# A change to a kernel

A Trainium2 kernel in Tile. Each change is traced through the code before it is run; then its result is given, and at the end why.

## The inputs

From the reference program:

~~~python
D_MODEL = 1024
BATCH = 1
SEQ = 512
DEPTH = 2
HEAD_DIM = 64
N_HEADS = D_MODEL // HEAD_DIM
N_KV_HEADS = 4
GROUP = N_HEADS // N_KV_HEADS
HQ = N_HEADS * HEAD_DIM
HKV = N_KV_HEADS * HEAD_DIM
N_A_LAYERS = DEPTH // 2
N_B_LAYERS = DEPTH - N_A_LAYERS
SWA_WINDOW = 128
Q_BLOCK = 128
N_BRANCH = 3
CMP_LEN = 32
CMP_STRIDE = 16
CMP_HIDDEN = 256
SEL_BLOCK = 64
SEL_TOP = 8
SEL_FORCE_LOCAL = 2
SEL_CHUNK = 32
NSA_WINDOW = 512
NUM_BUCKETS = 32
MAX_DISTANCE = 128
EPS = 1e-6
NEG = -1e30
FORCE_BONUS = 1e6
A_IN = 2 * HQ + 2 * HKV
B_IN = HQ + N_BRANCH * N_HEADS + N_BRANCH * HQ
CHUNK = 64
ML_HEADS = 4
ML_HD = 256
ML_W = ML_HEADS * ML_HD
ML_CONV = 4
GLA_HEADS = 4
GLA_DK = 64
GLA_DV = 128
GLA_WK = GLA_HEADS * GLA_DK
GLA_W = GLA_HEADS * GLA_DV
GLA_RANK = 16
GLA_TAU = 16.0
DSA_HEADS = 4
DSA_HD = 128
DSA_W = DSA_HEADS * DSA_HD
IDX_HEADS = 8
IDX_DIM = 64
TOPK_MAX = 256
REL_BUCKETS = 32
REL_MAX_DIST = 128
D_MIX = ML_W + GLA_W + DSA_W
_drawn_inputs = setup_inputs
def setup_inputs(seed=0):
    out = dict(first_inputs(seed))
    for name, value in second_inputs(seed + 1).items():
        if name != "x":
            out[name + "_2"] = value
    return out
def setup_inputs(seed=0):
    import zlib
    import numpy as np
    out = dict(_drawn_inputs(seed))
    spreads = {}
    factors = {'a_norm': 7.055,
     'a_q_gain': 8.0,
     'a_k_gain': 8.0,
     'kv_norm': 8.0,
     'kv_k_gain': 8.0,
     'cmp_k_pos': 8.0,
     'b_norm': 8.0,
     'b_q_gain': 8.0,
     'ml_conv_b_2': 200.0,
     'ml_b_i_2': 172.282,
     'ml_norm_g_2': 38.416,
     'gla_b_a_2': 64.0,
     'gla_norm_g_2': 56.776,
     'dsa_q_g_2': 64.0,
     'dsa_k_g_2': 64.0,
     'rel_bias_2': 200.0,
     'a_sink': 3.007,
     'cmp_v_pos': 8.0,
     'norm_g_2': 8.0,
     'ml_conv_w_2': 2.81,
     'ml_b_f_2': 2.989,
     'gla_w_a_2': 8.0}
    for name, (base, spread) in spreads.items():
        noise = np.random.default_rng([zlib.crc32(name.encode()), seed]).standard_normal(out[name].shape)
        drawn = base * np.exp(spread * noise) if base else spread * noise
        out[name] = jnp.asarray(drawn.astype(out[name].dtype))
    for name, factor in factors.items():
        out[name] = (out[name] * factor).astype(out[name].dtype)
    return out
~~~

## The kernel

This version passes the check below. Parts that the changes do not touch are left out, as marked.

~~~python
import math
from contextlib import ExitStack
import numpy as np
import concourse.bass as bass
import concourse.tile as tile
from concourse import bacc, mybir
from concourse._compat import with_exitstack
F32 = mybir.dt.float32
F32R = mybir.dt.float32r
I32 = mybir.dt.int32
AF = mybir.ActivationFunctionType
OP = mybir.AluOpType
# ... lines 13 to 16 left out
SEQ = 512
NT = 4
P = 128
NEG = -1e30
# ... lines 21 to 32 left out
def constants():
# ... lines 34 to 45 left out
    c["c_line_b"] = line(bucket_causal(dist), dist < 0, 31)
    c["c_line_d"] = line(bucket_both(-dist), np.zeros(384, bool), 15)
    q, k = np.meshgrid(np.arange(P), np.arange(-8, 8), indexing="ij")
    dc = (q - 16 * k - 31).T.reshape(-1)
    c["c_cmp"] = line(bucket_causal(dc), dc < 0, 31).reshape(33, 16, P)
    kk, qq = np.meshgrid(np.arange(P), np.arange(P), indexing="ij")
    c["c_tri"] = np.where(kk <= qq, 0.0, NEG).astype(np.float32)
# ... lines 53 to 60 left out
class Ctx:
    def __init__(s, ctx, tc, ia, oa):
        s.ctx, s.tc, s.nc, s.ia, s.oa = ctx, tc, tc.nc, ia, oa
# ... lines 64 to 68 left out
        s.tmpp = s.pool("tmp", 4)
        s.small = s.small_x = s.pool("small_x", 2)
        s.dram = ctx.enter_context(tc.tile_pool(name="dram", bufs=1, space=DRAM))
# ... lines 72 to 74 left out
        s.xhi = s.xp.tile([P, 8, SEQ], F32R, name="xhi")
        s.xlo = s.xp.tile([P, 8, SEQ], F32R, name="xlo")
# ... lines 77 to 79 left out
    def pool(s, name, bufs, **kw):
        return s.stack.enter_context(s.tc.tile_pool(name=name, bufs=bufs, reuse_waits="tile", **kw))
    def bank(s, tag, bufs):
        return s.ps.tile([P, 512], F32, name="b_" + tag, tag=tag, bufs=bufs)
    def banks(s, name, t, sc):
        s.PSB = {"g": 2, "t": t, "s": sc, "o": 1}
        s.ps = s.pool(name, 1, space=PSUM)
    def tmp(s, name):
        return s.tmpp.tile([P, 512], F32, name=name, tag="tmp")
# ... lines 89 to 91 left out
    def epage(s):
        return s.tmpp.tile([P, 512], F32, name="E", tag="E", bufs=s.EB)
# ... lines 94 to 103 left out
    def rstd(s, ss, n, width, tag, bufs=2):
        nc = s.nc
        v, h, t = [s.small.tile([P, n], F32, name=f"r{c}", tag=f"r{c}{n}") for c in "vht"]
        nc.vector.tensor_scalar(v, ss, 1.0 / width, EPS, op0=OP.mult, op1=OP.add)
        nc.vector.tensor_scalar(h, ss, -0.5 / width, -0.5 * EPS, op0=OP.mult, op1=OP.add)
        y = s.small.tile([P, n], F32, name="rr", tag=tag, bufs=bufs)
        nc.vector.tensor_scalar(y.bitcast(I32), v.bitcast(I32), -0.5, 1597463007.0, op0=OP.mult, op1=OP.add)
        for _ in range(3):
# ... lines 112 to 115 left out
                nc.vector.tensor_tensor(t, t, h, OP.mult)
            nc.vector.scalar_tensor_tensor(y, t, 1.5, y, op0=OP.add, op1=OP.mult)
        return y
    def bcast_row(s, pool, src, n, name, **kw):
        t = pool.tile([P, n], F32, name=name, **kw)
        s.nc.sync.dma_start(t, bass.AP(tensor=src.tensor, offset=src.offset, ap=[[0, P], [1, n]]))
        return t
    RAW, HI = 3, 5
    def w(s, key):
        if not s.pieces:
            s.prefetch(0, 1)
        while s.coming:
            s.coming.pop(0)[1]()
        name, w = s.pieces
        assert name == key, (name, key)
        n = sum(len(a) // (4 if a[0][2] <= 256 else 2) for a in w)
        s.gone, s.units = 0, s.next_units
        s.prefetch(n, -(-w[0][0][2] // P))
        w = [[(h, l) for h, l, _ in a] for a in w]
# ... lines 135 to 141 stand in the diff
            return
        name, args = s.plan.pop(0)
        s.pieces = name, [[] for _ in args]
        s.next_units = sum(-(-a[3] // P) * a[2] * 3 for a in args)
        free = lambda i: 0 if i < 0 else 1 - (1 - (i + 1) / max(held, 1)) / blocks
        i = 0
        for out, (segs, kt0, nkt, width, *gain) in zip(s.pieces[1], args):
            ku = 4 if width <= 256 else 2
            for u in range(0, nkt, ku):
                load, split = s.piece(out, segs, kt0, u, min(ku, nkt - u), ku, width, *gain)
                if i >= s.RAW:
                    s.coming.insert(-1, (s.coming[-2][0], load))
                else:
                    s.coming.insert(i, (0, load))
                s.coming.append((max(s.EARLY if held else 0, free(i - s.HI + held)), split))
                i += 1
        s.progress(0)
    def progress(s, n):
        s.gone += n
        if s.behind:
            work, every = s.behind
            s.behind_at += n
            while s.behind and s.behind_at >= every:
                s.behind_at -= every
                if next(work, None) is None:
                    s.behind = None
        while s.coming and s.gone >= s.coming[0][0] * s.units:
            s.coming.pop(0)[1]()
    def piece(s, out, segs, kt0, u, n, ku, width, gain=None):
        nc = s.nc
        c = slice(0, width)
        view = lambda t: t.rearrange("p a b -> p (a b)").rearrange("p (k c) -> p k c", k=ku)
        t = []
        def load():
            raw = view(s.wp.tile([P, 2, 512], F32, name="wraw", tag="wraw", bufs=s.RAW))
            t.append(raw)
            if sum(g[2] for g in segs) < width:
                nc.gpsimd.memset(raw[:, :n, c], 0.0)
            for src, col, w, at in segs:
                src2 = src[(kt0 + u) * P:(kt0 + u + n) * P, col:col + w].rearrange("(k p) c -> p k c", p=P)
                nc.sync.dma_start(raw[:, :n, at:at + w], src2)
# ... lines 183 to 189 stand in the diff
                    js = slice(j, j + max(1, h // 2))
                    nc.vector.tensor_tensor(lo[:, js, c], raw[:, js, c], hi[:, js, c].bitcast(F32), OP.subtract)
            else:
                g = gain[:, u:u + n]
                for j in range(n):
                    nc.scalar.activation(hi[:, j, c], raw[:, j, c], AF.Copy, scale=g[:, j:j + 1])
                for j in range(h):
                    nc.vector.scalar_tensor_tensor(lo[:, j, c], raw[:, j, c], g[:, j:j + 1], hi[:, j, c].bitcast(F32), op0=OP.mult, op1=OP.subtract)
                if h < n:
                    nc.gpsimd.tensor_tensor(raw[:, h:n, c], raw[:, h:n, c], g[:, h:, None].to_broadcast([P, n - h, width]), OP.mult)
            for j in range(h, n, max(1, n // 2)):
                js = slice(j, j + max(1, n // 2))
                nc.gpsimd.tensor_tensor(lo[:, js, c], raw[:, js, c], hi[:, js, c].bitcast(F32), OP.subtract)
            for j in range(n):
                out.append((hi[:, j], lo[:, j], width))
        return load, split
    def gemm_n_slices(s, wts, width, evac, lhs=None, toks=range(NT), tag="g"):
        nc = s.nc
        lhs = lhs or (lambda k, t: (s.xhi[:, k, t * P:(t + 1) * P], s.xlo[:, k, t * P:(t + 1) * P]))
        for t in toks:
            ps = s.bk(tag)
            n = len(wts)
            for k, (h, l) in enumerate(wts):
# ... lines 213 to 219 left out
                if k % 4 == 3 or k == n - 1:
                    yield 3 * (k % 4 + 1)
    def gemm_n(s, *args, **kw):
        for _ in s.gemm_n_slices(*args, **kw):
            pass
    def gemm_t_slices(s, wts, cols, evac, tag="g"):
        nc = s.nc
        for c in cols:
            ps = s.bk(tag)
            n = len(wts)
            for k, (h, l) in enumerate(wts):
# ... lines 231 to 236 left out
                if k % 4 == 3:
                    yield 12
    def x_rstd(s, t):
        nc = s.nc
        small, s.small = s.small, s.small_x
        ss = s.small.tile([P, 3], F32, name="ss1", tag="ss1")
        for h in range(2):
            sq = s.tmp("sq")
# ... lines 245 to 247 left out
        s.small = small
        return r
    rows = None
    def gain_rows(s, gain):
        rows = [s.epage() for _ in range(2)]
# ... lines 253 to 255 left out
    def norm_x(s, gain=None):
# ... lines 257 to 259 left out
        for t in range(NT):
            r = s.x_rstd(t)
            for h in range(2):
                xs = s.tmp("xs")
# ... lines 264 to 281 left out
        pt = s.bk("t")
# ... lines 283 to 285 left out
        pt = s.bk("t")
# ... lines 287 to 297 left out
    def toeplitz(s, table33, nh, line, name):
        nc = s.nc
        ln = s.epage()[:33, :384]
        nc.sync.dma_start(ln, s.ia[line])
        d = s.dram.tile([s.COPIES, nh, 384], F32, name=name)
        n = min(s.COPIES, P // nh)
        for c in range(0, s.COPIES, n):
            ps = s.bk("t")
            nc.tensor.matmul(ps[:n * nh, :384], table33[:, :n * nh], ln, start=True, stop=True)
            sb = s.epage()[:n * nh, :384]
            nc.vector.tensor_copy(sb, ps[:n * nh, :384])
            nc.sync.dma_start(d[c:c + n].rearrange("q h u -> (q h) u"), sb)
        return d
    def toeplitz_read(s, out, d, h0, nh):
        w = d.shape[1] * 384
        for h in range(nh):
            s.nc.sync.dma_start(out[:, h], bass.AP(tensor=d.tensor, offset=d.offset + (h0 + h) * 384 + 127,
                                                   ap=[[w - 16, 8], [w - 1, 16], [1, 256]]))
    def table33(s, src, nh, name):
        nc, n = s.nc, min(s.COPIES, P // nh)
        t = s.cst.tile([33, n * nh], F32, name=name)
        nc.sync.dma_start(t[:32, :nh], src)
# ... lines 320 to 337 stand in the diff
        th = s.tmp("th") if th is None else th
        nc.scalar.activation(th[:, :w], ps, AF.Tanh, scale=0.5)
        nc.vector.scalar_tensor_tensor(out, th[:, :w], 1.0, ps, op0=OP.add, op1=OP.mult)
    def sumsq(s, out, src, sq, nh, hd, eng=None):
        nc = s.nc
        sq = s.tmp("sq") if sq is None else sq
        if eng is nc.scalar:
            nc.scalar.activation(sq[:, :nh * hd], src, AF.Square)
        else:
            nc.gpsimd.tensor_tensor(sq[:, :nh * hd], src, src, OP.mult)
        nc.vector.tensor_reduce(out, sq[:, :nh * hd].rearrange("p (h d) -> p h d", d=hd), AX.X, OP.add)
    def q_group(s, wts, wk, out):
        nc = s.nc
        qr = [wk.tile([P, 256], F32, name="qr", tag="qr", bufs=6) for _ in range(NT)]
        qss = s.small.tile([P, NT, 4], F32, name="qss", bufs=2)
        sz = [wk.tile([P, 256], F32, name="sz", tag="sz", bufs=s.SZ) for _ in range(NT)]
        def ev(t, ps):
            nc.scalar.copy(qr[t], ps[:, :256])
            s.silu2(sz[t], ps[:, 256:])
            s.sumsq(qss[:, t], qr[t], None, 4, 64)
        yield from s.gemm_n_slices(wts, 512, ev)
# ... lines 359 to 368 left out
        pt = s.bk("t")
# ... lines 370 to 379 left out
        pt = s.bk("t")
# ... lines 381 to 391 left out
        pt = s.bk(bank)
# ... lines 393 to 403 left out
    def pipeline_slices(s, steps):
        n = len(steps)
        stages = s.STAGES
        for i in range(-2, n + 1):
            for d, f in stages:
                if 0 <= i + d < n:
                    getattr(steps[i + d], f)()
                    if f != "done":
                        yield steps[i + d].work / 3
    def weave(s, main, fill):
# ... lines 414 to 423 left out
        for f in fill:
            for _ in f:
                pass
    def pipeline(s, steps, fill):
# ... lines 428 to 445 left out
        for f in fill:
            for _ in f[3]:
# ... lines 448 to 466 left out
    def w_out_slices(s, ws, lhs):
        nc = s.nc
        for t in range(NT):
            for n in range(2):
                def ev(t, ps):
                    nc.vector.tensor_tensor(s.x[:, t, n * 512:(n + 1) * 512], s.x[:, t, n * 512:(n + 1) * 512], ps, OP.add)
                yield from s.gemm_n_slices(ws[n], 512, ev, lhs=lhs, toks=[t])
    def w_out(s, *args):
        for _ in s.w_out_slices(*args):
# ... lines 476 to 483 left out
def layer_a(s):
    nc, tc, ia = s.nc, s.tc, s.ia
    outer = s.stack
    with ExitStack() as st:
        s.stack = st
        s.banks("ps_a", 3, 2)
        s.small = s.pool("small_a", 6)
        lp = s.pool("a1", 1)
        wk = s.wk = s.pool("a2", 2)
        s.norm_x(ia["a_norm"][0])
        gq = s.bcast_row(lp, ia["a_q_gain"], 64, "gq")
        gk = s.bcast_row(lp, ia["a_k_gain"], 64, "gk")
        gqk = lp.tile([P, 64], F32, name="gqk")
        nc.vector.scalar_tensor_tensor(gqk, gq, 0.125, gk, op0=OP.mult, op1=OP.mult)
        sink = s.bcast_row(lp, ia["a_sink"], 16, "sink")
        nsink = lp.tile([P, 16], F32, name="nsink")
        nc.vector.tensor_scalar(nsink, sink, -1.0, None, op0=OP.mult)
        kT = lp.tile([P, 4, 2, SEQ], F32R, name="kT")
        v = lp.tile([P, NT, 256], F32, name="v")
        wts = s.w("kv")
        kr = [wk.tile([P, 256], F32, name="kr", tag="qr", bufs=6) for _ in range(NT)]
        kss = s.small.tile([P, NT, 4], F32, name="kss", tag="qss", bufs=2)
# ... lines 506 to 513 left out
        line = s.toeplitz(s.rel33, 16, "c_line_a", "line_a")
        s.load_gains()
        def project(g):
            wts = s.w(f"q{g}")
            out = []
            yield from s.q_group(wts, wk, out)
# ... lines 520 to 523 left out
        class Step:
# ... lines 525 to 531 left out
            def scores(self):
                g, n, k0, bias = self.g, self.n, self.k0, self.bias
                gs = slice(4 * g, 4 * g + 4)
                mx = s.small.tile([P, 4], F32, name="mx")
                nm = s.small.tile([P, 4], F32, name="nm")
                sm = s.small.tile([P, 4], F32, name="sm")
                self.rd = rd = s.small.tile([P, 4], F32, name="rd")
                self.E = E = [s.epage().rearrange("p (a n) -> p a n", a=2) for _ in range(2)]
                for pr in range(2):
# ... lines 541 to 546 left out
                    for a in range(2):
                        h = 2 * pr + a
                        nc.vector.tensor_tensor_reduce(E[pr][:, a, :n], Sv[:, a, :n], bias[:, h, 256 - n:], 1.0, -3e38, OP.add, OP.max, mx[:, h:h + 1])
# ... lines 550 to 563 left out
                    for a in range(2):
                        for b in range(nb):
                            nc.tensor.transpose(pt[:, (a * nb + b) * P:(a * nb + b + 1) * P], E[pr][:, a, b * P:(b + 1) * P], s.ident)
                    PT = s.ppage()
                    nc.vector.tensor_copy(PT[:, :2 * n], pt[:, :2 * n])
                    for a in range(2):
                        h = 2 * pr + a
                        for b in range(nb):
                            nc.tensor.matmul(po[:, h * 64:(h + 1) * 64], PT[:, (a * nb + b) * P:(a * nb + b + 1) * P],
                                             v[:, k0 // P + b, g * 64:(g + 1) * 64], start=b == 0, stop=b == nb - 1)
                self.og = og = s.opage()
                nc.vector.scalar_tensor_tensor(og.rearrange("p (h d) -> p h d", d=64), po.rearrange("p (h d) -> p h d", d=64), 0.5,
                                               self.rd[:, :, None].to_broadcast([P, 4, 64]), op0=OP.mult, op1=OP.mult)
                nc.gpsimd.tensor_tensor(og, og, self.sz[self.t], OP.mult)
            def done(self):
                if self.t == 0:
                    outs[self.g] = [wk.tile([P, 2, SEQ], F32R, name=f"oT{i}", bufs=3) for i in range(2)]
                s.to_T(self.og, outs[self.g], slice(self.t * P, (self.t + 1) * P))
        def out(g):
# ... lines 583 to 596 stand in the diff
def compress(s, wk, R, w1, w2, posT):
    nc = s.nc
    parts, wts = {}, {}
    for k in (0, 2, 8, 10, 4, 6, 12, 14):
        raw = s.ppage().rearrange("p (k c) -> p k c", k=2)
        nc.sync.dma_start(raw, w1[k * P:(k + 2) * P].rearrange("(k p) c -> p k c", p=P))
        for j in range(2):
            hl = s.tmpp.tile([P, 2, 256], F32R, name="w1s", tag="E", bufs=s.EB)
            nc.scalar.activation(hl[:, 0], raw[:, j], AF.Copy)
            nc.vector.tensor_tensor(hl[:, 1], raw[:, j], hl[:, 0].bitcast(F32), OP.subtract)
            wts[k + j] = hl[:, 0], hl[:, 1]
    for half in range(2):
        pt = s.bk("s")
        for j in range(4):
            nc.tensor.transpose(pt[:, j * P:(j + 1) * P], R[half][:, j * P:(j + 1) * P], s.ident)
        pt3 = pt.rearrange("p (j n) -> p j n", j=4)
        for k0, sh in ((0, 0), (8, 1)):
            kk = k0 + 4 * half
            uv = wk.tile([P, 2, 4, P], F32R, name="uv", tag="bias", bufs=2)
            for j in range(4):
# ... lines 617 to 633 left out
    pt = s.bk("s")
# ... lines 635 to 642 left out
    ia, gkv = s.ia, s.gains[:, :8]
# ... lines 644 to 652 left out
def layer_b(s):
    nc, tc, ia = s.nc, s.tc, s.ia
    outer = s.stack
    with ExitStack() as st:
        s.stack = st
        s.banks("ps_b", 3, 2)
        s.small = s.pool("small_b", 4)
        if not s.gains_known:
            s.load_gains()
        lp = s.pool("b1", 1)
        wk = s.pool("b2", 2)
        s.norm_x()
        gq = s.bcast_row(lp, ia["b_q_gain"], 64, "gq")
        gk = s.bcast_row(lp, ia["kv_k_gain"], 192, "gk")
        nc.vector.scalar_tensor_tensor(gk.rearrange("p (b d) -> p b d", d=64), gk.rearrange("p (b d) -> p b d", d=64), 0.125,
                                       gq[:, None, :].to_broadcast([P, 3, 64]), op0=OP.mult, op1=OP.mult)
        kvd = s.dram.tile([2, SEQ, 256], F32, name="kvd")
        kT = [lp.tile([P, 4, SEQ], F32R, name=f"kT{b}") for b in range(2)]
        v = [lp.tile([P, NT, 256], F32, name=f"v{b}") for b in range(2)]
        VBD = lp.tile([P, 4, 4, 64], F32, name="VBD")
        kcT = lp.tile([P, P], F32R, name="kcT")
        cb, line = s.cb, s.line_b
        gt = lp.tile([P, NT, 48], F32, name="gt")
# ... lines 676 to 678 left out
        pt = s.bk("t")
        nc.tensor.transpose(pt[:, :32], pos, s.ident[:32, :32])
        posT = lp.tile([P, 32], F32, name="posT")
        nc.vector.tensor_copy(posT, pt[:, :32])
        wts = s.w("kvc")
        def ev_c(t, ps):
            pg = s.tmp("kvc")
# ... lines 686 to 688 left out
        def rescale(t):
            ts = slice(t * P, (t + 1) * P)
            for k in range(0, 8, 4):
                ks = slice(k, k + 4)
                hi, lo = s.xhi[:, ks, ts], s.xlo[:, ks, ts]
                f = s.tmp("rescale").rearrange("p (k n) -> p k n", k=4)
# ... lines 695 to 698 left out
        def branch(b, after=None):
            wts = s.w(f"kv{b}")
            kr = [wk.tile([P, 256], F32, name="kr", tag="qr", bufs=6) for _ in range(NT)]
            kss = s.small.tile([P, NT, 4], F32, name="kss", tag="qss", bufs=2)
# ... lines 703 to 717 left out
        for b in range(2):
            R = [wk.tile([P, 8 * 64], F32, name=f"R{b}{i}", tag="oT2", bufs=s.OT2) for i in range(2)]
            for i in range(2):
                for h in range(4):
                    nc.sync.dma_start(R[i][h * 32:(h + 1) * 32].rearrange("p (l d) -> p l d", d=64),
                                      bass.AP(tensor=kvd.tensor, offset=kvd.offset + (b * SEQ + 8 * i) * 256 + h * 64,
                                              ap=[[16 * 256, 32], [256, 8], [1, 64]]))
            Rt.append(R)
# ... lines 726 to 729 left out
        kc = lp.tile([P, 64], F32, name="kc")
        nc.scalar.activation(kc, pc[:, :64], AF.Copy, scale=0.5)
        css = s.small.tile([P, 1], F32, name="css")
# ... lines 733 to 738 left out
        for g in range(4):
            hT4 = s.epage()[:, :256].rearrange("p (j a c) -> p j a c", j=2, a=4)
# ... lines 741 to 748 left out
        def project_q(g):
            wts = s.w(f"q{g}")
            out = []
            yield from s.q_group(wts, wk, out)
# ... lines 753 to 756 left out
        def project_z(g):
            wts = s.w(f"z{g}")
            def ev(t, ps):
                for b in range(2):
                    sz = wk.tile([P, 256], F32, name="sz", tag="sz", bufs=s.SZ)
                    s.silu2(sz, ps[:, 256 * b:256 * b + 256])
                    groups[g][1][b + 1].append(sz)
            yield from s.gemm_n_slices(wts, 512, ev)
        groups, outs = {}, {}
        for _ in project_q(0):
# ... lines 767 to 773 left out
        gts = s.tmp("gts")
        nc.scalar.activation(gts[:48], pg[:48], AF.Tanh, scale=0.5)
        pt = s.bk("t")
# ... lines 777 to 797 left out
        class Compressed:
            def __init__(self, bl):
                self.bl, self.work = bl, 1.5
            def queries(self):
                self.bl.qT = s.q_packs2(groups[self.bl.g][0], self.bl.t, wk)
            def scores(self):
# ... lines 804 to 810 left out
                self.E = E = s.epage()[:, :128].rearrange("p (h c) -> p h c", h=4)
# ... lines 812 to 818 left out
                mx = s.small.tile([P, 4], F32, name="mxc")
                self.den = den = s.small.tile([P, 4], F32, name="denc")
# ... lines 821 to 834 left out
        class Pair:
            def __init__(self, bl, b, pr):
                self.bl, self.b, self.pr, self.work = bl, b, pr, 1 + bl.t
            def queries(self):
                pass
            def scores(self):
# ... lines 841 to 846 left out
                if self.pr == 0:
                    bl.sm = s.small.tile([P, 2, 4], F32, name="sm")
                sm = bl.sm
                self.sm = sm
                mx = s.small.tile([P, 2, 2], F32, name="mx")
                nm = s.small.tile([P, 2], F32, name="nm")
                self.E = []
                for a in range(2):
# ... lines 855 to 858 left out
                    E = s.epage()
                    self.E.append(E)
                    nc.vector.tensor_tensor_reduce(E[:, far:n], S[:, far:n], bias[:, h, 256 - near:], 1.0, -3e38, OP.add, OP.max, mx[:, 0, a:a + 1])
# ... lines 862 to 886 left out
                        nc.tensor.matmul(bl.po[:, h * 64:(h + 1) * 64], PT[:, k * P:(k + 1) * P], v[b][:, k, g * 64:(g + 1) * 64],
                                         start=k == 0, stop=k == t)
                if self.pr:
                    sm = self.sm
                    if t > 1:
                        nc.vector.tensor_tensor(sm[:, 0], sm[:, 0], sm[:, 1], OP.add)
                    bl.gate(bl.po, sm[:, 0], b + 1)
            def done(self):
                bl = self.bl
                if self.b and self.pr:
                    o = wk.tile([P, 2, 2, P], F32R, name="oT", tag="oT2", bufs=s.OT2)
                    outs[bl.g, bl.t] = o
                    s.to_T(bl.acc, (o[:, 0], o[:, 1]), slice(0, P))
        steps = []
        for g in range(4):
            for t in range(NT):
                bl = Block(g, t)
                steps += [Compressed(bl)] + [Pair(bl, b, pr) for b in range(2) for pr in range(2)]
        def out(g):
# ... lines 906 to 914 stand in the diff
O_MQ, O_MK, O_MV, O_MO, O_MZ, O_MI, O_MF = 0, 1024, 2048, 3072, 4096, 5120, 5124
O_GQ, O_GK, O_GV, O_GA, O_GR = 5128, 5384, 5640, 6152, 6168
O_DQ, O_DK, O_DV, O_DZ, O_IQ, O_IK, O_IW = 6680, 7192, 7704, 8216, 8728, 9240, 9304
R_I, R_A, R_F, R_W = 64, 68, 96, 100
def logsig(s, out, src, bias, wk, rows):
    nc = s.nc
    a = s.tmp("ls")[rows]
    nc.scalar.activation(a, src, AF.Abs, bias=bias)
    nc.scalar.activation(a, a, AF.Exp, scale=-1.0)
    nc.scalar.activation(a, a, AF.Ln, bias=1.0)
    nc.vector.tensor_scalar(out, src, bias, 0.0, op0=OP.add, op1=OP.min)
    nc.vector.tensor_tensor(out, out, a, OP.subtract)
def plan_c(s, L):
    w_in, w_o = s.ia["w_in_2"][L], s.ia["w_out_2"][L]
    def win(*segs):
        out, at = [], 0
        for c, w in segs:
            out.append((w_in, c, w, at))
            at += w
        return [(out, 0, 8, at)]
    W = {"narrow": [([(w_in, O_IK, 64, 0), (w_in, O_MI, 4, R_I), (w_in, O_GA, 16, R_A), (w_in, O_MF, 4, R_F), (w_in, O_IW, 8, R_W)], 0, 8, 128)],
         "index": win((O_IQ, 512))}
    for i in range(2):
        W[f"gv{i}"] = win((O_GV + 256 * i, 256), (O_GR + 256 * i, 256))
        W[f"gq{i}"] = win((O_GQ + P * i, P), (O_GK + P * i, P))
        W[f"go{i}"] = s.out_plan(w_o, 8 + 2 * i)
        W[f"dq{i}"] = win((O_DQ + 256 * i, 256), (O_DK + 256 * i, 256))
        W[f"dv{i}"] = win((O_DV + 256 * i, 256), (O_DZ + 256 * i, 256))
        W[f"do{i}"] = s.out_plan(w_o, 12 + 2 * i)
        W[f"mv{2 * i}"] = win((O_MV + 512 * i, 512))
    for i in range(4):
        W[f"mq{i}"] = win((O_MQ + 256 * i, 256), (O_MK + 256 * i, 256))
        W[f"mo{i}"] = win((O_MO + 256 * i, 256), (O_MZ + 256 * i, 256))
        W[f"mw{i}"] = s.out_plan(w_o, 2 * i)
    order = []
    for what, t in all_events():
        if what not in ("attend", "top_keys", "keys_known"):
            order += WEIGHTS[t[0]][what](t[1]) if t else [what]
    return [(n, W[n]) for n in order]
WEIGHTS = {"g": {"early": lambda i: [f"gv{i}"], "project": lambda i: [f"gq{i}"], "finish": lambda i: [f"go{i}"]},
           "m": {"early": lambda i: [] if i % 2 else [f"mv{i}"], "project": lambda i: [f"mq{i}"], "gates": lambda i: [f"mo{i}"], "finish": lambda i: [f"mw{i}"]},
# ... lines 956 to 964 stand in the diff
def events():
    def one(e):
        what, _, t = e.partition(" ")
        return what, int(t) if t.isdigit() else (t[0], int(t[1])) if t else None
    for e in EVENTS.replace("\n", " ").split(","):
        main, _, fill = e.partition("/")
        yield one(main.strip()), [one(f.strip()) for f in fill.split("+") if f.strip()]
def all_events():
    for e, fill in events():
        yield e
        yield from fill
def layer_c(s, L):
    nc, tc, ia = s.nc, s.tc, s.ia
    outer = s.stack
    with ExitStack() as st:
        s.stack = st
        s.banks(f"ps_c{L}", 2, 3)
# ... lines 982 to 988 stand in the diff
        k = type("K", (), {})()
        k.L, k.lp = L, lp
        k.pen = s.dram.tile([SEQ, SEQ], F32, name=f"pen{L}")
        tasks = {(n, i): c(s, k, i) for n, c, m in (("g", Gla, 2), ("m", Mlstm, 4), ("d", Dsa, 2)) for i in range(m)}
        common = {"narrow": narrow, "index": index_scores, "top_keys": top_keys}
        run = lambda e: getattr(tasks[e[1]], e[0])() if e[1] else common[e[0]](s, k)
        for e, fill in events():
            if e in ROWS:
                tasks["m", ROWS[e]].row()
            if e[0] == "top_keys":
                s.behind = top_keys(s, k), e[1]
            elif e[0] == "keys_known":
                for _ in s.behind[0] if s.behind else []:
                    pass
                s.behind = None
            else:
                s.weave(run(e), [(UNITS[f[0], f[1][0]], run(f)) for f in fill])
    s.stack = outer
def narrow(s, k):
    nc, ia, L, lp = s.nc, s.ia, k.L, k.lp
    k.vec = vec = lp.tile([P, 82], F32, name="vec")
    rows = s.tmp("rows")
    for j in range(4):
        nc.sync.dma_start(rows[16 * j:16 * j + 16, :P], ia["ml_conv_w_2"][L, j].rearrange("(c p) -> c p", p=P))
    nc.sync.dma_start(rows[64:80, :P], ia["ml_conv_b_2"][L].rearrange("(c p) -> c p", p=P))
    nc.sync.dma_start(rows[80:82, :P], ia["gla_b_a_2"][L].rearrange("(c p) -> c p", p=P))
    pt = s.bk("t")
    nc.tensor.transpose(pt[:, :82], rows[:82, :P], s.ident[:82, :82])
    nc.vector.tensor_copy(vec, pt[:, :82])
    bif = lp.tile([P, 1], F32, name="bif")
    nc.sync.dma_start(bif[R_I:R_I + 4], ia["ml_b_i_2"][L].rearrange("(c p) -> c p", p=1))
    nc.sync.dma_start(bif[R_F:R_F + 4], ia["ml_b_f_2"][L].rearrange("(c p) -> c p", p=1))
    k.misc = misc = lp.tile([P, SEQ], F32, name="misc")
    k.wa = lp.tile([P, 256], F32, name="wa")
    nc.vector.memset(k.wa, 0.0)
    nc.sync.dma_start(k.wa[R_A:R_A + 16], ia["gla_w_a_2"][L])
    wts = s.w("narrow")
    k.ik = s.role(2, [2, SEQ], F32R, "ik")
    def ev_m(c, ps):
        nc.scalar.copy(misc, ps)
        s.split_evac(ps[:64], k.ik[:64, 0], k.ik[:64, 1])
# ... lines 1030 to 1036 stand in the diff
    nc.vector.tensor_tensor_scan(F[fr], s.ones[fr].to_broadcast([4, SEQ]), lf[fr], 0.0, OP.mult, OP.add)
    nc.vector.tensor_copy(lf[ir], F[fr])
    nc.vector.scalar_tensor_tensor(misc[ir], misc[ir], bif[ir], lf[ir], op0=OP.add, op1=OP.subtract)
    nc.vector.tensor_tensor_scan(nG[ir], s.ones[ir].to_broadcast([4, SEQ]), misc[ir], 0.0, OP.mult, OP.max)
    nc.vector.tensor_tensor(lf[ir], lf[ir], nG[ir], OP.add)
    nc.vector.tensor_scalar(misc[fr], lf[ir], -1.0, 85.0, op0=OP.mult, op1=OP.min)
    nc.vector.tensor_scalar(nG[ir], nG[ir], -1.0, None, op0=OP.mult)
    k.nGd = s.dram.tile([4, SEQ], F32, name=f"nGd{L}")
    nc.sync.dma_start(k.nGd, nG[ir])
    mT = lp.tile([P, NT, 64], F32, name="mT")
    pt = s.bk("t")
    for t in range(NT):
        nc.tensor.transpose(pt[:, t * P:(t + 1) * P], misc[:, t * P:(t + 1) * P], s.ident)
    nc.vector.tensor_copy(mT, pt.rearrange("p (t c) -> p t c", t=NT)[:, :, 64:])
    k.en = lp.tile([P, NT, 4], F32, name="en")
    nc.scalar.activation(k.en, mT[:, :, R_F - 64:R_F - 60], AF.Exp)
    k.gN = mT[:, :, 0:4]
    k.iwa = iwa = lp.tile([P, NT, 8], F32, name="iwa")
    k.iws = iws = lp.tile([P, NT, 8], F32, name="iws")
    iw = mT[:, :, R_W - 64:R_W - 56]
    nc.vector.scalar_tensor_tensor(iwa, iw, -1.0, iw, op0=OP.mult, op1=OP.max)
    nc.vector.tensor_scalar(iwa, iwa, 8.0 ** -0.5 / 8.0, None, op0=OP.mult)
    nc.vector.tensor_scalar(iws, iw, 0.0, 2.0, op0=OP.is_ge, op1=OP.mult)
    nc.vector.tensor_scalar(iws, iws, -1.0, None, op0=OP.add)
def index_scores(s, k):
    nc = s.nc
    ik, iwa, iws = k.ik, k.iwa, k.iws
    wts = s.w("index")
    sc2 = [s.role(3 + i, [2, SEQ], F32, f"sc{i}") for i in range(2)]
    sc = [sc2[t // 2][:, t % 2] for t in range(NT)]
    def ev(c, ps):
        iq = s.role(c % 2, [2, SEQ], F32R, "iq")
        s.split_evac(ps, iq[:, 0], iq[:, 1])
        for t in range(NT):
            n = (t + 1) * P
            S = [s.bk("s") for _ in range(2)]
            for m, (i, j) in enumerate(((0, 0), (0, 1), (1, 0))):
                for hh in range(2):
                    r = slice(64 * hh, 64 * hh + 64)
                    nc.tensor.matmul(S[hh][:, :n], iq[r, i, t * P:(t + 1) * P], ik[r, j, :n], start=m == 0, stop=m == 2)
            for hh in range(2):
                h = 2 * c + hh
                rl = s.epage()
                nc.scalar.activation(rl[:, :n], S[hh][:, :n], AF.Relu, scale=iwa[:, t, h:h + 1])
                if h == 0:
                    nc.vector.tensor_scalar(sc[t][:, :n], rl[:, :n], iws[:, t, h:h + 1], None, op0=OP.mult)
                else:
                    nc.vector.scalar_tensor_tensor(sc[t][:, :n], rl[:, :n], iws[:, t, h:h + 1], sc[t][:, :n], op0=OP.mult, op1=OP.add)
    yield from s.gemm_t_slices(wts, range(4), ev)
    k.sc = sc
def top_keys(s, k):
    nc, sc = s.nc, k.sc
# ... lines 1089 to 1108 stand in the diff
    def early(self):
        s, k, c = self.s, self.k, self.c
        nc, ia = s.nc, s.ia
        self.v = v = s.role(3, [NT, 256], F32, "gv")
        self.sz = sz = s.role(4, [NT, 256], F32, "gsz")
        gain = s.bcast_row(k.lp, ia["gla_norm_g_2"][k.L, 256 * c:256 * c + 256], 256, "ggain", tag="gain", bufs=2)
        wts = s.w(f"gv{c}")
        def ev(t, ps):
            nc.scalar.copy(v[:, t], ps[:, :256])
            s.silu2(sz[:, t], ps[:, 256:])
            nc.gpsimd.tensor_tensor(sz[:, t], sz[:, t], gain, OP.mult)
        yield from s.gemm_n_slices(wts, 512, ev)
    def project(self):
        s, k, c = self.s, self.k, self.c
        nc = s.nc
        qk = s.role(0, [2, SEQ], F32, "gqk")
        self.q, self.k_ = qk[:, 0], qk[:, 1]
        self.b = b = s.role(1, [SEQ], F32, "gb")
        pa = s.bk("g")
        nc.tensor.matmul(pa, k.wa[:, c * P:(c + 1) * P], k.misc, start=True, stop=True)
        la = s.tmp("la")
# ... lines 1130 to 1137 left out
        yield from s.gemm_t_slices(wts, range(2), ev)
    def attend(self):
# ... lines 1140 to 1145 left out
        for lv in range(7):
# ... lines 1147 to 1149 left out
            e = s.epage()
            mid = view(b)[:, :, 0, half - 1:half].to_broadcast([P, SEQ // (2 * half), half])
# ... lines 1152 to 1166 left out
            yield 0.06
        qk = s.tmp("gqk")
        nc.gpsimd.tensor_tensor(qk, q, kk, OP.mult)
        dg = s.small.tile([P, NT, 2], F32, name="gdg")
# ... lines 1171 to 1176 left out
        ss = s.small.tile([P, NT, 2], F32, name="gss")
        qhs, kNs = St[:, 2], St[:, 3]
        nc.gpsimd.memset(St[:, 0:2], 0.0)
        self.oT = oT = [s.role(8 + i, [2, SEQ], F32R, f"goT{i}") for i in range(2)]
        for i in range(NT):
# ... lines 1182 to 1193 left out
            if i < NT - 1:
# ... lines 1195 to 1205 left out
                dc = s.small.tile([P, 1], F32, name="gdc")
# ... lines 1207 to 1218 left out
            yield 0.13
# ... lines 1220 to 1224 left out
    def finish(self):
        oT = self.oT
        yield from self.s.w_out_slices(self.s.w(f"go{self.c}"), lambda k, t: (oT[0][:, k, t * P:(t + 1) * P], oT[1][:, k, t * P:(t + 1) * P]))
class Mlstm:
    def __init__(self, s, k, h):
        self.s, self.k, self.h = s, k, h
    def early(self):
# ... lines 1232 to 1236 left out
        vs = [s.role(6, [NT, 257], F32, "mv") for _ in range(2)]
# ... lines 1238 to 1244 left out
        yield from s.gemm_n_slices(wts, 512, ev)
    def project(self):
# ... lines 1247 to 1249 left out
        self.T = T = [[s.role(2 * n + i, [2, SEQ], F32R, f"mT{n}{i}") for i in range(2)] for n in range(2)]
        def ev_c(c, ps):
            ct = 2 * h + c % 2 + 8 * (c // 2)
            y = s.tmp("my")
            nc.scalar.activation(y, ps, AF.Identity, scale=vec[:, 48 + ct:49 + ct], bias=vec[:, 64 + ct:65 + ct])
            for j in (1, 2, 3):
                w = vec[:, 16 * (3 - j) + ct:16 * (3 - j) + ct + 1]
                nc.vector.scalar_tensor_tensor(y[:, j:], ps[:, :SEQ - j], w, y[:, j:], op0=OP.mult, op1=OP.add)
            th = s.tmp("mth")
# ... lines 1259 to 1263 left out
        yield from s.gemm_t_slices(wts, range(4), ev_c)
    def row(self):
        s, k, h = self.s, self.k, self.h
        self.gb = s.role(5, [SEQ + 256], F32, "mgb")
        s.nc.sync.dma_start(self.gb[:, :SEQ], bass.AP(tensor=k.nGd.tensor, offset=k.nGd.offset + h * SEQ, ap=[[0, P], [1, SEQ]]))
    def attend(self):
# ... lines 1270 to 1273 left out
        At = [A[:, 0:512], A[:, 512:896], gb[:, SEQ:], A[:, 896:]]
        (qh, ql), (kh, kl) = self.T
        for sb in range(NT):
            n = SEQ - sb * P
# ... lines 1278 to 1283 left out
            W = s.epage()
# ... lines 1285 to 1287 left out
            if n > P:
                nc.scalar.activation(W[:, P:n], gb[:, (sb + 1) * P:SEQ], AF.Exp, bias=g)
            nc.vector.scalar_tensor_tensor(At[sb], S[:, :n], 1.0 / 64.0, W[:, :n], op0=OP.mult, op1=OP.mult)
            yield 0.15
        self.O = O = s.role(7, [NT, 256], F32, "mO")
        self.rd = rd = s.small.tile([P, NT], F32, name="mrd")
        for t in range(NT):
# ... lines 1295 to 1300 left out
            yield 0.1
        nc.vector.reciprocal(rd, rd)
    def gates(self):
        s, k, h, O, rd = self.s, self.k, self.h, self.O, self.rd
        nc, ia = s.nc, s.ia
        wts = s.w(f"mo{h}")
        gain = s.bcast_row(k.lp, ia["ml_norm_g_2"][k.L, 256 * h:256 * h + 256], 256, "mgain", tag="gain", bufs=2)
        self.oT = oT = [s.role(8 + i, [2, SEQ], F32R, f"moT{i}") for i in range(2)]
        def ev(t, ps):
            th = s.tmp("mtho")
# ... lines 1311 to 1317 left out
        ss = s.small.tile([P, NT], F32, name="mss")
        yield from s.gemm_n_slices(wts, 512, ev)
# ... lines 1320 to 1324 left out
    def finish(self):
        s, h, oT = self.s, self.h, self.oT
        yield from s.w_out_slices(s.w(f"mw{h}"), lambda k, t: (oT[0][:, k, t * P:(t + 1) * P], oT[1][:, k, t * P:(t + 1) * P]))
class Dsa:
    def __init__(self, s, k, p):
        self.s, self.k, self.p = s, k, p
    def early(self):
        s, k, p = self.s, self.k, self.p
        nc, ia = s.nc, s.ia
        if p == 0:
            gq = s.bcast_row(k.lp, ia["dsa_q_g_2"][k.L], P, "dgq")
            k.dgk = s.bcast_row(k.lp, ia["dsa_k_g_2"][k.L], P, "dgk")
            nc.vector.scalar_tensor_tensor(k.dgk, k.dgk, P ** -0.5, gq, op0=OP.mult, op1=OP.mult)
        wts = s.w(f"dq{p}")
        self.qT = qT = [s.role(i, [2, SEQ], F32R, f"dq{i}") for i in range(2)]
        self.kT = kT = [s.role(2 + i, [2, SEQ], F32R, f"dk{i}") for i in range(2)]
        def ev_qk(t, ps):
            x = s.tmp("dqk")
            nc.scalar.copy(x, ps)
            ss = s.small.tile([P, 4], F32, name="dss")
# ... lines 1345 to 1351 left out
        yield from s.gemm_n_slices(wts, 512, ev_qk)
    def project(self):
# ... lines 1354 to 1361 left out
        yield from s.gemm_n_slices(wts, 512, ev_vz)
        self.bias = k.lp.tile([P, 2, 256], F32, name="dbias")
        s.toeplitz_read(self.bias, s.line_d, 2 * p, 2)
    def attend(self):
        s = self.s
        self.oT = [s.role(8 + i, [2, SEQ], F32R, f"doT{i}") for i in range(2)]
        self.pbs = s.role(5, [2, 2, 256], F32, "dpb")
        yield from s.pipeline_slices([DsaBlock(self, t) for t in range(NT)])
    def finish(self):
        oT = self.oT
        yield from self.s.w_out_slices(self.s.w(f"do{self.p}"), lambda k, t: (oT[0][:, k, t * P:(t + 1) * P], oT[1][:, k, t * P:(t + 1) * P]))
class DsaBlock:
    def __init__(self, d, t):
        self.d, self.t, self.work = d, t, (1 + t) / 10
# ... lines 1376 to 1379 left out
    def scores(self):
# ... lines 1381 to 1385 left out
        pen = s.pens.tile([P, SEQ], F32, name="pen")
        nc.sync.dma_start(pen[:, :n], d.k.pen[ts, :n])
        pb = d.pbs[:, t % 2]
        nc.gpsimd.tensor_tensor(pb[:, :, 256 - near:], d.bias[:, :, 256 - near:], pen[:, None, far:n].to_broadcast([P, 2, near]), OP.add)
        self.sm = sm = s.small.tile([P, 2], F32, name="dsm")
        self.E = []
        for j in range(2):
# ... lines 1393 to 1396 left out
            E = s.epage()
            self.E.append(E)
            mx = s.small.tile([P, 2], F32, name="dmx")
            nm = s.small.tile([P, 1], F32, name="dnm")
            nc.vector.tensor_tensor_reduce(E[:, far:n], S[:, far:n], pb[:, j, 256 - near:], 1.0, -3e38, OP.add, OP.max, mx[:, 0:1])
            if far:
                nc.vector.tensor_tensor_reduce(E[:, :far], S[:, :far], pen[:, :far], 1.0, -3e38, OP.add, OP.max, mx[:, 1:2])
# ... lines 1404 to 1427 left out
def consts_c(s):
    nc, ia = s.nc, s.ia
# ... lines 1430 to 1432 left out
    m = s.epage()[:, :448].rearrange("p (l t) -> p l t", l=7).bitcast(I32)
    nc.sync.dma_start(m, ia["c_gmask"])
    nc.gpsimd.tensor_copy(s.gmask, m)
    s.heads2 = s.cstc.tile([P, 2], F32, name="heads2")
    nc.vector.memset(s.heads2, 0.0)
    nc.vector.memset(s.heads2[:64, 0:1], 1.0)
    nc.vector.memset(s.heads2[64:, 1:2], 1.0)
    s.ones = s.cstc.tile([P, 1], F32, name="ones")
    nc.vector.memset(s.ones, 1.0)
@with_exitstack
def tile_stack(ctx, tc, *aps):
    nc = tc.nc
    ia = dict(zip(_NAMES, aps))
    out = aps[-1]
    s = Ctx(ctx, tc, ia, None)
    xt = lambda a: a[0].rearrange("(t p) d -> p t d", p=P)
    nc.sync.dma_start(s.x[:, 0], xt(ia["x"])[:, 0])
    s.rows = s.gain_rows(ia["a_norm"][0])
    s.plan = plan_a(s) + plan_b(s) + plan_c(s, 0) + plan_c(s, 1)
    s.prefetch(0, 1)
# ... lines 1453 to 1461 stand in the diff
        nc.sync.dma_start(xt(out)[:, t], s.x[:, t])
_INS = ["x", "rel_table", "a_norm", "a_w_in", "a_q_gain", "a_k_gain", "a_sink", "a_w_out", "kv_norm", "kv_w",
        "kv_k_gain", "cmp_k_pos", "cmp_k_w1", "cmp_k_w2", "cmp_v_pos", "cmp_v_w1", "cmp_v_w2", "b_norm", "b_w_in",
        "b_q_gain", "b_w_out", "norm_g_2", "w_in_2", "ml_conv_w_2", "ml_conv_b_2", "ml_b_i_2", "ml_b_f_2",
        "ml_norm_g_2", "gla_w_a_2", "gla_b_a_2", "gla_norm_g_2", "dsa_q_g_2", "dsa_k_g_2", "w_out_2", "rel_bias_2"]
_NAMES = _INS + list(CONSTS)
def kernel(**inputs):
    from concourse.bass_utils import run_bass_kernel_spmd
    arrays = {n: np.ascontiguousarray(np.asarray(inputs[n])) for n in _INS}
    arrays.update(CONSTS)
    nc = bacc.Bacc("TRN2", target_bir_lowering=False, num_devices=1)
    ins = [nc.dram_tensor(f"in_{n}_dram", list(arrays[n].shape), mybir.dt.from_np(arrays[n].dtype), kind="ExternalInput").ap()
           for n in _NAMES]
    out = nc.dram_tensor("out_0_dram", [1, SEQ, D], F32, kind="ExternalOutput").ap()
    with tile.TileContext(nc, schedule_with_timeline_sim=True) as tc:
        tile_stack(tc, *ins, out)
    res = run_bass_kernel_spmd(nc, [{f"in_{n}_dram": arrays[n] for n in _NAMES}], core_ids=[0])
    return np.asarray(res.results[0]["out_0_dram"])
~~~

## The check

Each version is built for the chip and then run in the instruction-level simulator with its race detector on. The run must end, and the outputs must be finite and agree with the reference within bounds. A version can fail by a data race, a semaphore race, a deadlock, NaN or inf, wrong values, a read of memory that it has not written, or a refusal by the build. The simulator fills memory that was never written with NaN and refuses most reads of bytes that still belong to an earlier tile. Tile gives a tile its slot at its first write; tiles of one tag take their slots in the order in which the code first writes them, while other ready work may be reordered; a deadlock over slots is found when the kernel is built.

## Change 1, to the kernel above

~~~diff
--- before.py
+++ after.py
@@ -135,7 +135,7 @@
         return w if len(w) > 1 else w[0]
     behind, behind_at = None, 0
     pieces, coming, EARLY = None, [], 0.3
-    pool_lo = False
+    dve_lo = 0.5
     def prefetch(s, held, blocks):
         s.pieces, s.coming = None, []
         if not s.plan:
@@ -183,7 +183,7 @@
         def split():
             raw = t[0]
             hi, lo = [view(s.wp.tile([P, 2, 512], F32R, name=n, tag=n, bufs=s.HI)) for n in ("whi", "wlo")]
-            h = 0 if s.pool_lo else n
+            h = int(n * s.dve_lo)
             if gain is None:
                 nc.scalar.activation(hi[:, :n, c], raw[:, :n, c], AF.Copy)
                 for j in range(0, h, max(1, h // 2)):
@@ -320,18 +320,21 @@
         nc.vector.memset(t[32:33], NEG)
         nc.vector.tensor_copy(t[:32, nh:].rearrange("p (n h) -> p n h", h=nh), t[:32, None, :nh].to_broadcast([32, n - 1, nh]))
         return t
-    def later_biases(s):
-        nc = s.nc
-        s.line_b = s.toeplitz(s.rel33, 16, "c_line_b", "line_b")
-        s.line_d = s.toeplitz(s.table33(s.ia["rel_bias_2"], 4, "rel33d"), 4, "c_line_d", "line_d")
+    def cmp_table(s):
+        oc = [s.epage()[:33].rearrange("p (a b) -> p a b", a=4) for _ in range(4)]
+        for c in range(4):
+            s.nc.sync.dma_start(oc[c], s.ia["c_cmp"][:, 4 * c:4 * c + 4])
+        return oc
+    def later_biases(s, oc):
+        nc = s.nc
         s.cb = s.cst.tile([P, 16, 16], F32, name="cb")
         pt = s.bk("t")
         for c in range(0, 16, 4):
-            oc = s.epage()[:33].rearrange("p (a b) -> p a b", a=4)
-            nc.sync.dma_start(oc, s.ia["c_cmp"][:, c:c + 4])
             for j in range(4):
-                nc.tensor.matmul(pt[:, (c + j) * 16:(c + j + 1) * 16], oc[:, j], s.rel33[:, :16], start=True, stop=True)
+                nc.tensor.matmul(pt[:, (c + j) * 16:(c + j + 1) * 16], oc[c // 4][:, j], s.rel33[:, :16], start=True, stop=True)
         nc.vector.tensor_copy(s.cb, pt[:, :256].rearrange("p (c h) -> p h c", h=16))
+        s.line_b = s.toeplitz(s.rel33, 16, "c_line_b", "line_b")
+        s.line_d = s.toeplitz(s.rel33d, 4, "c_line_d", "line_d")
     def silu2(s, out, ps, th=None):
         nc = s.nc
         w = ps.shape[-1]
@@ -583,14 +586,15 @@
             oT = outs[g]
             yield from s.w_out_slices(s.w(f"o{g}"), lambda k, t: (oT[0][:, k, t * P:(t + 1) * P], oT[1][:, k, t * P:(t + 1) * P]))
         groups, outs = {}, {}
+        oc = s.cmp_table()
         for _ in project(0):
             pass
-        s.later_biases()
+        s.later_biases(oc)
         what = {"q": (96, project), "o": (48, out)}
-        s.pool_lo = True
+        s.dve_lo = 0
         s.pipeline([Step(g, t) for g in range(4) for t in range(NT)],
                    [(a, b, what[n[0]][0], what[n[0]][1](int(n[1]))) for n, a, b in FILL_A])
-        s.pool_lo = False
+        s.dve_lo = 0.5
         for _ in out(3):
             pass
     s.stack = outer
@@ -906,9 +910,9 @@
             yield from s.w_out_slices(s.w(f"o{g}"), lambda k, t: (outs[g, t][:, 0, k], outs[g, t][:, 1, k]))
         what = {"z": (96, project_z), "q": (96, project_q), "o": (48, out)}
         fill = [(a, b, what[n[0]][0], what[n[0]][1](int(n[1]))) for n, a, b in FILL_B]
-        s.pool_lo = True
+        s.dve_lo = 0
         s.pipeline(steps, fill)
-        s.pool_lo = False
+        s.dve_lo = 0.5
         for _ in out(3):
             pass
     s.stack = outer
@@ -956,9 +960,9 @@
            "d": {"early": lambda i: [f"dq{i}"], "project": lambda i: [f"dv{i}"], "finish": lambda i: [f"do{i}"]}}
 UNITS = {("early", "g"): 96, ("project", "g"): 48, ("finish", "g"): 48, ("early", "m"): 96, ("project", "m"): 96, ("gates", "m"): 96, ("finish", "m"): 48,
          ("early", "d"): 96, ("project", "d"): 96, ("finish", "d"): 48}
-EVENTS = """early m0, narrow, index, project m0, attend m0, gates m0, project g0, top_keys 6, early g0, finish m0,
-            attend g0 / project g1, project m2, keys_known, early g1, project d0, attend g1 / early m1 + finish g0,
-            project m1, attend m1, early d0, finish g1, gates m1, attend d0, early d1, finish m1, early m2, finish d0,
+EVENTS = """early m0, narrow, index, project m0, attend m0, gates m0, project g0, top_keys 16, early g0, finish m0,
+            attend g0 / project g1, project m2, early g1, project d0, attend g1 / early m1 + finish g0,
+            project m1, attend m1, early d0, finish g1, gates m1, keys_known, attend d0, early d1, finish m1, early m2, finish d0,
             attend m2 / project m3, early m3, gates m2, project d1, attend m3, finish m2, attend d1, gates m3,
             finish d1, finish m3"""
 ROWS = {("project", ("m", 0)): 0, ("project", ("m", 1)): 1, ("finish", ("d", 0)): 2, ("project", ("d", 1)): 3}
@@ -982,7 +986,7 @@
         s.small = s.pool(f"small_c{L}", 4)
         lp = s.pool(f"c{L}", 1)
         s.rp = s.pool(f"r{L}", 2)
-        s.pens = s.pool(f"pens{L}", 2)
+        s.pens = s.pool(f"pens{L}", 3)
         s.norm_x(ia["norm_g_2"][L])
         if L == 0:
             consts_c(s)
@@ -1030,7 +1034,7 @@
         nc.scalar.activation(k.ik[64:], k.ik[:64].bitcast(F32), AF.Copy)
     yield from s.gemm_t_slices(wts, [0], ev_m)
     fr, ir = slice(R_F, R_F + 4), slice(R_I, R_I + 4)
-    k.nG = nG = lp.tile([P, SEQ], F32, name="nG")
+    nG = s.tmp("nG")
     lf = s.tmp("lf")
     F = s.tmp("F")
     logsig(s, lf[fr], misc[fr], bif[fr], None, fr)
@@ -1089,20 +1093,24 @@
     nc.vector.memset(sc[0][:, :P], 0.0)
     nc.vector.memset(sc[0][:64, 64:P], NEG)
     nc.sync.dma_start(k.pen[0:P, 0:P], sc[0][:, :P])
+    work = []
     for t in range(1, NT):
         n = (t + 1) * P
         nc.vector.memset(sc[t][:64, n - 64:n], -3.0e38)
-        w = s.pens.tile([P, SEQ], F32, name="topw", tag="pen")
-        cur = sc[t][:, :n]
-        for _ in range(16):
-            m8 = s.small.tile([P, 8], F32, name="m8")
-            nc.vector.max(m8, cur)
-            nc.vector.match_replace(w[:, :n], m8, cur, -3.3e38)
-            cur = w[:, :n]
-            yield (t + 1) / 144
-        nc.vector.tensor_tensor(w[:, :n], w[:, :n], sc[t][:, :n], OP.is_ge)
-        nc.gpsimd.tensor_scalar(w[:, :n], w[:, :n], NEG, None, op0=OP.mult)
-        nc.sync.dma_start(k.pen[t * P:(t + 1) * P, :n], w[:, :n])
+        work.append((t, s.pens.tile([P, SEQ], F32, name="topw", tag="pen")[:, :n], sc[t][:, :n]))
+    def best8(w, cur):
+        m8 = s.small.tile([P, 8], F32, name="m8")
+        nc.vector.max(m8, cur)
+        nc.vector.match_replace(w, m8, cur, -3.3e38)
+    for t, w, cur in work:
+        best8(w, cur)
+        yield
+    for t, w, _ in work:
+        for _ in range(15):
+            best8(w, w)
+            yield
+        nc.vector.tensor_scalar(w, w, -3.2e38, NEG, op0=OP.is_ge, op1=OP.mult)
+        nc.sync.dma_start(k.pen[t * P:(t + 1) * P, :(t + 1) * P], w)
 class Gla:
     def __init__(self, s, k, c):
         self.s, self.k, self.c = s, k, c
@@ -1453,9 +1461,11 @@
     for t in range(1, NT):
         nc.sync.dma_start(s.x[:, t], xt(ia["x"])[:, t])
     s.rel33 = s.table33(ia["rel_table"], 16, "rel33")
+    s.rel33d = s.table33(ia["rel_bias_2"], 4, "rel33d")
     layer_a(s)
     layer_b(s)
     s.cstc = s.pool("cstc", 1)
+    s.dve_lo = 1
     for L in range(2):
         layer_c(s, L)
     for t in range(NT):
~~~

### Trace

1. The diff in order.
 - `pool_lo` becomes `dve_lo`, and `split` gets `h = int(n * s.dve_lo)`. It touches the tiles wraw, whi and wlo.
 - `cmp_table` writes four E pages early. `later_biases(oc)` reads them, fills one "t" bank and `s.cb`, and then builds line_b and line_d.
 - Layers A and B switch `dve_lo` between 0 and 0.5.
 - EVENTS: `top_keys 6` becomes `top_keys 16`, and `keys_known` moves from before `early g1` to before `attend d0`.
 - The pens pool goes from 2 to 3 slots of 2048 bytes.
 - nG moves from `lp` to the "tmp" tag.
 - `top_keys` is reordered into one first round over three pages and then 15 rounds per page, with a new final mask and bare `yield`s.
 - `rel33d` is built before layer A, and `dve_lo = 1` is set for layer C.

2. `split`, run by hand.
 - n=4 at 0.5 gives h=2. The Vector loop has step 1 and covers j=0,1. The GpSimd loop `range(2, 4, 2)` covers 2:4.
 - n=2 gives h=1: Vector covers 0 and GpSimd covers 1:2.
 - At 0 GpSimd takes 0:2 and 2:4. At 1 Vector takes 0:2 and 2:4, and the GpSimd loop is empty.
 - In the gain branch GpSimd scales `raw[:, h:n]` by `g[:, h:, None]`, broadcast to [P, n-h, width]. With n=4 and h=2 both are two columns wide.
 - The Vector lines multiply `raw[:, j]` by g for j<h only, so no piece is scaled twice. `hi` reads raw before the in-place scaling in code order, so the write-after-read is tracked.
 - All operands are in SBUF, which is legal for GpSimd. Each lo slice is written once, so this closes.

3. `cmp_table`.
 - Are four E pages held across `project(0)` too many? `s.EB` is left out. `compress` takes eight tiles of tag E (k = 0, 2, 8, 10, two each) for the `half` 0 products, so four slots are likely.
 - The printed part of `q_group` takes tmp and wk tiles, not E pages.
 - The index `oc[c // 4]` with c=0,4,8,12 reads pages 0..3. Page c holds `c_cmp[:, 4c:4c+4]`, shape [33,4,128], as the old code loaded it.
 - Columns (c+j)*16 run from 0 to 255 of one bank. Each product is a single start/stop group, and nothing accumulates after a later clear.
 - The pages are freed by those matmuls, before `toeplitz` asks for more. Closed.

4. `rel33d`. `table33` writes rows 0..31 by DMA, row 32 by memset, and the copies by `tensor_copy`, before `layer_a`. With nh=4 the width is at most 32*4=128. The reader is `s.toeplitz(s.rel33d, 4, ...)`, a later line under the same name. Closed.

5. nG as a tmp tile.
 - The first writes in `narrow` after the product are `a` (inside `logsig`), `lf`, `F` and then nG. That is four tiles on four slots, and `a` is dead by then.
 - `rows` was released by its transpose.
 - The last printed read of nG is `nc.sync.dma_start(k.nGd, nG[ir])`. Later rows read `k.nGd`.
 - Only partitions `ir` are written, and only those are read. No printed line reads `k.nG`.
 - Space: 2048 bytes leave `lp` and 2048 enter pens, a net of zero.

6. Pens and the arithmetic of `top_keys`, assuming the generator runs to its end.
 - Three pages are alive on three slots. The DSA readers of tag "pen" come after `keys_known`.
 - `best8(w, w)` is an in-place replacement, the same form as the old rounds 2 to 16. Rounds per page: 1+15=16, so 128 keys.
 - Replaced entries hold -3.3e38, below -3.2e38, giving 0 times NEG, which is zero. Entries left alone, -3.0e38 included, give NEG. This equals the old comparison against sc.
 - The arithmetic closes. sc is even read for a shorter time, which eases the role 3 and 4 slots.

7. Who runs the generator? `s.behind = top_keys(s, k), e[1]`, with e[1]=16 because "16".isdigit(). `progress` pulls it, and the diff does not alter it:
 `if next(work, None) is None:` / `s.behind = None`.
 The old body yielded `(t + 1) / 144`, a number that is not None, so only exhaustion returned None. The new body has bare `yield` in both loops, and a bare yield makes `next` return None. Is that taken for the end? Nothing in the test separates the two.

8. First trip.
 - `top_keys 16` only stores the pair. `early g0` then runs a 512-wide product whose slices yield 12 units per four k tiles, eight slices over four tokens, 96 in all.
 - The body of `weave` is left out. `progress` is the only printed place that advances `gone`, which releases the `coming` weight splits before `w` drains the rest, so the woven slices likely pass through it.
 - Once `behind_at` reaches 16, `next(work, None)` runs: the sc[0] memsets, the store of `k.pen[0:P, 0:P]`, memsets in sc[1..3], three `tile()` calls, and one `best8` for t=1. The bare yield returns None, and `s.behind = None` drops the generator.
 - The `while s.behind and ...` loop stops. No second trip exists: 1 of the 48 rounds is traced. The pages for t=2 and t=3 are never written, and no final mask or store is emitted for t=1..3.

9. Can `keys_known` rescue it? Its line is `for _ in s.behind[0] if s.behind else []:`. By then `s.behind` is None, so the loop runs over an empty list. The units between the two events far exceed 16: `early g0` alone has 96. The move of the event changes nothing here.

10. The reader. `DsaBlock.scores` does `nc.sync.dma_start(pen[:, :n], d.k.pen[ts, :n])`.
 - For t=0 it reads [0:128, 0:128], which was stored.
 - For t=1 it reads rows 128..255, columns 0..255 of `pen0`. The only remaining writer of `k.pen` is the store of [0:P, 0:P], so these bytes have no writer. t=2 and t=3 are the same.
 - The values would go through `tensor_tensor(pb..., pen...)` and the `tensor_tensor_reduce` with `pen[:, :far]` into the softmax. Never-written memory holds NaN in this simulator, so finite wrong values are not the likely form.
 - The order of DMAs does not matter, because no store exists to wait for.

11. Weighing. Steps 2 to 6 close: the split, the E pages, the tables, nG and the mask arithmetic hold. Step 8 is fixed when the program is traced and holds on every schedule: the background selection is dropped after its first round. The first fault met is the load of `k.pen` rows 128 and up, which nothing wrote, in `attend d0` of the first C layer. NaN downstream is the same fault seen later, and it is the second candidate for how the check names it. The forecast is a read of memory that was never written.

Verdict before the run: it reads memory that it has not written, or goes out of bounds (chance of passing: 3 in 100).

### Result

The version produced NaN or inf.

~~~text
NonfiniteError: pen0_9152 has 32768 nan elements, 100%
~~~

## Trying a fix

Step 8 found this fault: `pen0_9152` is `pen0`, and its 32768 NaN elements fit step 10's t=1 load, 128 rows by 256 columns. Both bare yields of `top_keys` must yield something other than None, so that `progress` and `keys_known` keep the generator until it ends.

~~~diff
--- before.py
+++ after.py
@@ -1105,9 +1105,9 @@
     for t, w, cur in work:
         best8(w, cur)
-        yield
+        yield True
     for t, w, _ in work:
         for _ in range(15):
             best8(w, w)
-            yield
+            yield True
         nc.vector.tensor_scalar(w, w, -3.2e38, NEG, op0=OP.is_ge, op1=OP.mult)
         nc.sync.dma_start(k.pen[t * P:(t + 1) * P, :(t + 1) * P], w)
~~~

With True, `next` returns None only at exhaustion, so all 48 rounds and the stores for t=1..3 are traced before `attend d0`. The new risk is what the early drop hid: three pen pages stay live across many events, and the scores must be released before `early g1` takes role 3. The three first rounds fall due within the 96 units of `early g0`, so that should hold. Left-out readers of nG remain a small doubt. Chance of passing: 90 in 100.

The patched version passed the check.

The run confirms that with `yield True` in both loops the values agree with the reference in the simulator; the patched version was not run on a chip. It also settles, there, the forecast's doubt about left-out readers of nG. The patch cures the fault and gives up no part of the change. A private end marker in `progress`, in place of None, would be another place to mend; no run tried it.

## Why change 1 failed

The rule is in the code: `progress` ends the background work with `if next(work, None) is None:`, so a value of None from a live generator and its exhaustion look alike, and a bare `yield` hands back None. The earlier kernel had the same test, but `yield (t + 1) / 144` is never None.

A chip would be harmed too: the stores are missing from the program, so the penalties for t=1 to 3 would be whatever that DRAM held (not run).

The trace in hindsight. The trace found the real cause, but the forecast kind was not the reported one: it named a never-written read, and the run reports NaN. Steps 7 and 8 decided it, step 9 closed the rescue by `keys_known`, and step 10 named the block that the message reports.

Step 11 is false where it takes NaN only as "the same fault seen later": the message reports NaN on `pen0` itself, and step 10 had already noted the NaN fill.

Steps 3 and 8 leaned on left-out lines (`s.EB`, the `weave` body). The printed runs settle both doubts: neither version was refused over slots, and had `progress` not pulled the generator in the failing version, `keys_known` would have run it to its end and its stores would have been there.

To carry over. When a change rewrites the yields of a generator, check what its driver does with the yielded value: under `next(work, None) is None`, a bare `yield` ends the work after one trip. Where unwritten memory is filled with NaN, a missing DRAM store may be reported as NaN at the load.
